# A change to a kernel

A Trainium2 kernel in raw Bass. Each change is traced through the code before it is run; then its result is given, and at the end why.

## The inputs

From the reference program:

~~~python
D_MODEL = 1024
BATCH = 1
SEQ = 1024
DEPTH = 2
ML_HEADS = 4
ML_DK = 64
ML_DV = 128
ML_CHUNK = 64
CONV_K = 4
GLA_HEADS = 4
GLA_DK = 64
GLA_DV = 128
GLA_CHUNK = 64
GLA_LOWRANK = 16
GLA_TAU = 16.0
ML_QK_W = ML_HEADS * ML_DK
ML_V_W = ML_HEADS * ML_DV
GLA_QK_W = GLA_HEADS * GLA_DK
GLA_V_W = GLA_HEADS * GLA_DV
AB_SPLITS = (2 * ML_QK_W, ML_V_W, ML_V_W, ML_HEADS, ML_HEADS, GLA_QK_W, GLA_QK_W, GLA_V_W, GLA_V_W, GLA_LOWRANK)
AB_IN = sum(AB_SPLITS)
AB_OUT = ML_V_W + GLA_V_W
SWA_Q_HEADS = 16
SWA_KV_HEADS = 2
SWA_HEAD_DIM = 64
SWA_GROUP = SWA_Q_HEADS // SWA_KV_HEADS
WINDOW = 128
ROT_DIM = SWA_HEAD_DIM // 4
ROPE_THETA = 500000.0
QKV_W = (SWA_Q_HEADS + 2 * SWA_KV_HEADS) * SWA_HEAD_DIM
N_GROUPS = 4
EXPERTS_PER_GROUP = 8
N_EXPERTS = N_GROUPS * EXPERTS_PER_GROUP
TOP_K = 2
D_FF_EXPERT = 512
MOE_BLOCK = 128
EPS = 1e-6
kernel_name = "hybrid_mlstm_gla_swa_hmoe"
F32 = jnp.float32
~~~

The reference program's inputs, by name, type and shape:

~~~text
x: float32 [1, 1024, 1024]
positions: int32 [1, 1024]
mix_norm: float32 [2, 1024]
ffn_norm: float32 [2, 1024]
final_norm: float32 [1024]
ab_w_in: float32 [1, 1024, 3096]
ab_conv_w: float32 [1, 4, 512]
ab_conv_b: float32 [1, 512]
ml_igate_b: float32 [1, 4]
ml_fgate_b: float32 [1, 4]
ml_head_norm: float32 [1, 512]
gla_w_lr_up: float32 [1, 16, 256]
gla_gate_b: float32 [1, 256]
gla_head_norm: float32 [1, 512]
ab_w_out: float32 [1, 1024, 1024]
swa_w_qkv: float32 [1, 1024, 1280]
swa_b_qkv: float32 [1, 1280]
swa_sinks: float32 [1, 16]
swa_w_o: float32 [1, 1024, 1024]
swa_b_o: float32 [1, 1024]
router_group_w: float32 [2, 1024, 4]
router_group_b: float32 [2, 4]
router_expert_w: float32 [2, 1024, 32]
router_expert_b: float32 [2, 32]
expert_w_gate: float32 [2, 32, 1024, 512]
expert_w_up: float32 [2, 32, 1024, 512]
expert_w_down: float32 [2, 32, 512, 1024]
~~~

## The kernel

This version passes the check below. Parts that the changes do not touch are left out, as marked.

~~~python
from contextlib import ExitStack
import concourse.bass as bass
from concourse import mybir
F32 = mybir.dt.float32
F32R = mybir.dt.float32r
I32 = mybir.dt.int32
U32 = mybir.dt.uint32
ALU = mybir.AluOpType
ACT = mybir.ActivationFunctionType
AX = mybir.AxisListType
ds = bass.ds
P = 128
BANK = 512
EPS = 1e-6
NEG = -1e30
ML_HEADS, GLA_HEADS, DK, DV = 4, 4, 64, 128
CONV_K = 4
LOWRANK = 16
# ... lines 19 to 25 left out
def bc(ap, axis, n):
    a = ap.unsqueeze(axis)
    shape = list(a.shape)
    shape[axis] = n
    return a.broadcast_to(shape)
# ... lines 31 to 41 left out
    def sb(self, name, shape, dtype=F32):
        return self.ctx.enter_context(self.nc.sbuf_tensor(f"{self.prefix}_{name}", shape, dtype))
# ... lines 44 to 46 left out
        self.sems.append(self.nc.alloc_semaphore(f"{self.prefix}_{name}"))
        return self.sems[-1]
class Stage:
# ... lines 50 to 55 stand in the diff
FAR = 99.0
class Routing:
    def __init__(self, mem):
# ... lines 59 to 61 left out
        small = mem.sb("choice", [P, 8])
        self.g_top, self.g_idx, self.idx, self.g_flags = small[:, 0:1], small[:, 1:2], small[:, 2:3], small[:, 4:8]
# ... lines 64 to 67 left out
        self.both, self.before = (exact[:, at:at + 128].rearrange("p (t e) -> p t e", t=4) for at in (768, 896))
# ... lines 69 to 97 left out
        last = v.tensor_scalar(R.before[:, 0], R.hot[:, 0, 0], 0.0, None, ALU.mult)
    else:
        last = v.tensor_tensor(R.before[:, t % 4], R.before[:, (t - 1) % 4].bitcast(F32), R.both[:, (t - 1) % 4].bitcast(F32), ALU.add)
    return last
def rank_tokens(mm, c, R, logits, t, ranks):
    mm(ranks, c["tri_strict"][:], R.both[:, t % 4], start=True, stop=False)
    return mm(ranks, c["ones_exact"][:], R.before[:, t % 4], start=False, stop=True)
def take_ranks(v, R, t, ranks):
    return v.tensor_tensor(R.work, R.hot[:, t % 2], bc(ranks, 1, 2), ALU.mult)
def mark_places(v, dve, c, R, t):
    v.tensor_reduce(R.place, R.work, AX.X, ALU.add)
    v.tensor_tensor(R.valued, R.hot[:, t % 2], bc(c["value"][:, :, t], 2, N_EXPERTS), ALU.mult)
    dve.drain()
    v.tensor_tensor(R.reached, bc(R.place, 2, LEVELS + 1), bc(c["limits"][:], 1, 2), ALU.is_ge)
    dve.drain()
    v.tensor_tensor(R.level, R.reached[:, :, 0:LEVELS], R.reached[:, :, 1:], ALU.subtract)
# ... lines 114 to 116 left out
    for k in range(2):
        v.tensor_tensor(R.block_hot[:, k], bc(R.level[:, k], 2, N_EXPERTS), bc(R.valued[:, k], 1, LEVELS), ALU.mult)
# ... lines 119 to 121 left out
        last = v.tensor_scalar(R.slot_hot[:, k], c["iota"][:], R.slot[:, k:k + 1], None, ALU.is_equal)
# ... lines 123 to 125 left out
        last = mm(entered, R.slot_hot[:, k], R.block_hot[:, k].rearrange("p l n -> p (l n)"), start=(k == 0), stop=(k == 1))
# ... lines 127 to 148 left out
def split_tensor(mem, name, shape):
    return mem.sb(f"{name}_hi", shape, F32R), mem.sb(f"{name}_lo", shape, F32R)
# ... lines 151 to 165 left out
def experts(nc, keeper, c, A, layer, R, logits, weight, u_rows, y_rows, raw, raw_ready, over, after, ahead):
# ... lines 167 to 171 left out
    with ExitStack() as ctx:
        mem = Memory(nc, ctx, f"exp{layer}", keeper)
        two = lambda name, shape, dt=F32: [mem.sb(f"{name}{j}", shape, dt) for j in range(2)]
# ... lines 175 to 179 left out
        weighted, tiles = layer == 1, 8 if layer == 1 else 1
# ... lines 181 to 183 left out
        (last_hi, last_lo), hot = split_tensor(mem, "last", [P, 1024]), mem.sb("hot", [P, 8, P], F32R)
# ... lines 185 to 193 left out
        zeroed, shifted, powered, diag_made, spread = (mem.sem(x) for x in ("zeroed", "shifted", "powered", "diag_made", "spread"))
# ... lines 195 to 265 left out
        def tensor(pe):
# ... lines 267 to 271 left out
                    last = nc.tensor.transpose(x_turned[:, k], x_rows[j][:, k * P:(k + 1) * P], c["ident"][:])
# ... lines 273 to 301 left out
                    last = nc.tensor.transpose(hid_turned[:, k], hid[:, k * P:(k + 1) * P], c["ident"][:])
                last.then_inc(hid_turned_s, 1)
            x_diag = [last_parts[:, half * BANK:(half + 1) * BANK] for half in range(2)]
            def spread_weights():
                pe.wait_ge(diag_made, 1)
                for half in range(2):
                    last = nc.tensor.matmul(y_out[:, half * BANK:(half + 1) * BANK], c["ones"][:],
                                            x_diag[half], start=True, stop=True)
# ... lines 310 to 314 left out
                    last = nc.tensor.transpose(x_turned[:, k], x_rows[0][:, k * P:(k + 1) * P], c["ident"][:])
# ... lines 316 to 338 left out
        def scalar(act):
            def make_hi(unit):
                act.wait_ge(raw_ready[raw_slot(unit)], loaded_count(unit))
                act.wait_ge(unit_done, number(unit) + 1)
                nc.scalar.activation(split[split_slot(unit)][0][:], raw[raw_slot(unit)][:], ACT.Copy).then_inc(hi_ready, 1)
            def x_high(e):
                act.wait_ge(x_turned_s, e + 1)
                nc.scalar.activation(x_hi[:], x_turned[:], ACT.Copy).then_inc(x_hi_s, 1)
# ... lines 347 to 350 left out
            def hid_high(e):
                act.wait_ge(hid_turned_s, e + 2)
                nc.scalar.activation(hid_hi[:], hid_turned[:], ACT.Copy).then_inc(hid_hi_s, 1)
            def copy_y(e, j, down_unit):
                act.wait_ge(unit_done, done_count(down_unit))
                act.wait_ge(y_free, e + 1)
                nc.scalar.activation(y[j][:], y_out[:], ACT.Copy).then_inc(y_copied, 1)
            over.scalar(act)
            act.wait_ge(shifted, 1)
            nc.scalar.activation(g_shift[:], g_shift[:], ACT.Exp)
            nc.scalar.activation(top[:, 1], top[:, 1], ACT.Exp).then_inc(powered, 1)
            for half, (turned, done) in enumerate(((first_turned, first_hi), (x_turned_s, x_hi_s))):
                act.wait_ge(turned, 1)
                nc.scalar.activation(x_hi[:, 4 * half:4 * half + 4], x_turned[:, 4 * half:4 * half + 4], ACT.Copy).then_inc(done, 1)
# ... lines 365 to 394 left out
            nc.scalar.activation(last_hi[:], y_out[:], ACT.Copy, scale=w_slot[:] if weighted else 1.0).then_inc(last_hi_made, 1)
# ... lines 396 to 398 left out
        def vector(dve):
# ... lines 400 to 402 left out
            def make_lo(unit):
                dve.wait_ge(hi_ready, number(unit) + 1)
                hi, lo = split[split_slot(unit)]
                nc.vector.tensor_tensor(lo[:], raw[raw_slot(unit)][:], hi[:].bitcast(F32), ALU.subtract).then_inc(lo_ready[split_slot(unit)], 1)
            def x_low(e):
                dve.wait_ge(x_hi_s, e + 1)
                nc.vector.tensor_tensor(x_lo[:], x_turned[:], x_hi[:].bitcast(F32), ALU.subtract).then_inc(x_cols_s, 1)
# ... lines 410 to 414 left out
            def hid_low(e):
                dve.wait_ge(hid_hi_s, e + 1)
                nc.vector.tensor_tensor(hid_lo[:], hid_turned[:], hid_hi[:].bitcast(F32), ALU.subtract).then_inc(hid_cols_s, 1)
# ... lines 418 to 422 left out
            v.tensor_tensor(g_shift[:], logits[:, :, 0:4], bc(g_top[:], 2, 4), ALU.subtract).then_inc(shifted, 1)
            make_lo((-1, 8))
            make_lo((-1, 9))
            for half, (made, done) in enumerate(((first_hi, first_lo), (x_hi_s, x_cols_s))):
                part = slice(4 * half, 4 * half + 4)
                dve.wait_ge(made, 1)
                v.tensor_tensor(x_lo[:, part], x_turned[:, part], x_hi[:, part].bitcast(F32), ALU.subtract).then_inc(done, 1)
# ... lines 430 to 447 left out
            if weighted:
                dve.drain()
                v.tensor_tensor(last_parts[:].rearrange("p (t n) -> p t n", t=8), bc(c["ident"][:], 1, 8), bc(w_last[:], 2, P), ALU.mult)\
                    .then_inc(diag_made, 1)
# ... lines 452 to 513 left out
def experts_over(nc, keeper, c, A, layer, R, u_rows, y_rows):
# ... lines 515 to 518 left out
    with ExitStack() as ctx:
        mem = Memory(nc, ctx, f"over{layer}", keeper)
        mem.sb("first", [P, 3 * 2048])
# ... lines 522 to 531 left out
        def each_block(engine, body, first=None, last=None):
# ... lines 533 to 574 left out
                    last = nc.tensor.transpose(x_turned[:, k], x_rows[:, k * P:(k + 1) * P], c["ident"][:])
# ... lines 576 to 584 left out
                    last = nc.tensor.transpose(hid_turned[:, k], hid[:, k * P:(k + 1) * P], c["ident"][:])
# ... lines 586 to 593 left out
        def scalar(act):
            def body(b, e):
# ... lines 596 to 599 left out
                nc.scalar.activation(y[:], y_out[:], ACT.Copy).then_inc(s["y_copied"], 1)
# ... lines 601 to 615 left out
def load_first_units(sp, A, layer, raw, raw_ready, slots=range(6)):
    for m, (name, e) in enumerate((("expert_w_gate", 0), ("expert_w_up", 0), ("expert_w_gate", 1))):
        src = A[name][layer, e].rearrange("(p a k) n -> a p k n", p=P, a=2)
        for half in range(2):
# ... lines 620 to 650 left out
def make_constants(nc, mem, A):
    c = {}
    for name, shape, dt in (
        ("ident", [P, P], F32), ("tri", [P, P], F32), ("tri_strict", [P, P], F32R), ("ones_exact", [P, P], F32R),
        ("tri_gla", [P, P], F32), ("causal_add", [P, P], F32), ("last_row", [P, P], F32),
        ("swa_add", [P, 2, P], F32),
        ("iota", [P, P], F32), ("token2", [P, 8], F32), ("eps", [P, 1], F32), ("sums", [P, 8], F32),
# ... lines 658 to 664 stand in the diff
    params = [("mix_gain0", A["mix_norm"][0], 8), ("mix_gain1", A["mix_norm"][1], 8), ("ml_gain", A["ml_head_norm"][0], 4), ("gla_gain", A["gla_head_norm"][0], 4),
              ("conv_b", A["ab_conv_b"][0], 4)] + [(f"conv_w{j}", A["ab_conv_w"][0, j], 4) for j in range(CONV_K)]
    params += [(f"ffn_gain{layer}", A["ffn_norm"][layer], 8) for layer in range(2)]
    at, row_loads = 0, []
# ... lines 669 to 673 left out
        at += n
    loads = [
        (c["gate_bias"][:, 0:4], broadcast_row(A["ml_igate_b"][0], P)),
# ... lines 677 to 683 stand in the diff
        loads.append((c["router_b"][:, layer, 4:36], broadcast_row(A["router_expert_b"][layer], P)))
# ... lines 685 to 691 stand in the diff
    pool.drain()
    down, up = ([[-1, P]], 1), ([[1, P]], -1)
    for name, (pattern, step), op, fill in (
        ("ident", down, ALU.not_equal, 1.0), ("tri", up, ALU.is_ge, 0.0),
        ("tri_gla", up, ALU.is_ge, 0.0), ("causal_add", down, ALU.is_ge, NEG),
# ... lines 697 to 699 left out
    nc.gpsimd.affine_select(out=c["last_row"][:], in_=c["last_row"][:], pattern=[[0, P]], compare_op=ALU.is_gt,
                            fill=1.0, base=P - 1, channel_multiplier=-1)
    for slot, (pattern, step), op in ((0, up, ALU.is_gt), (1, down, ALU.is_ge)):
        part = c["swa_add"][:, slot]
# ... lines 704 to 706 left out
    nc.gpsimd.tensor_tensor(c["tri_strict"][:], c["tri"][:], c["ident"][:], ALU.subtract)
# ... lines 708 to 715 left out
def layer0(nc, c, A, h, row_loads, const_loads, logits, router, gate_rows, u_rows, R, raw_ring, ring_ready, ahead):
    T, SLOTS, RAW, UNITS = 8, 3, 3, 9
    with ExitStack() as ctx:
        ahead.place(nc, 0, None)
        mem = Memory(nc, ctx, "l0")
# ... lines 721 to 728 stand in the diff
        with ExitStack() as under:
            first = Memory(nc, under, "l0r")
            first.sb("pad", [P, 8, 1024])
            w_raw = first.sb("w_raw", [P, 8, 1024])
        w_hi, w_lo = split_tensor(mem, "w", [P, 8, 1024])
        with ExitStack() as under:
            first = Memory(nc, under, "l0w")
            raw = [first.sb(f"raw{j}", [P, BANK]) for j in range(RAW)]
            unit_hi, unit_lo = split_tensor(first, "unit", [P, UNITS, BANK])
            stage = [first.sb(f"stage{j}", [P, BANK]) for j in range(2)]
        att, k_rows, k_end_rows = mem.sb("att", [P, BANK]), mem.sb("k_rows", [P, 4 * DK]), mem.sb("k_end_rows", [P, 4 * DK])
# ... lines 740 to 745 left out
        o_hi, o_lo = split_tensor(mem, "o", [P, 8, P])
        gain_row, r_cols = mem.sb("gain_row", [P, 1024]), mem.sb("r_cols", [P, 8, P])
        s_even.append(mem.sb("s_even1", [P, 2, DV]))
        k_end.append(mem.sb("k_end1", [P, 2, P]))
        prob, prob_t = mem.sb("prob", [P, BANK]), mem.sb("prob_t", [P, BANK])
        at_gqk = 4 * (CONV_K - 1 + 1024)
# ... lines 752 to 758 stand in the diff
        z_log = grow.rearrange("p a t -> p (a t)")
        chunks = lambda x: x.rearrange("p (k n) -> p k n", n=P)
        heads = lambda x: x.rearrange("p (h t) -> p h t", h=4)
        small = lambda name, n=4: mem.sb(name, [P, T, n])
# ... lines 763 to 765 left out
        if_rows = part_of(0, 8)
        fabs, lexp, logf, bcum, r, top, m_prev, big_m, carried, m_last = (part_of(64 + 32 * j, 4) for j in range(10))
        neg_m, floor, s_inter, k_weight, decay = (small(x) for x in ("neg_m", "floor", "s_inter", "k_weight", "decay"))
        mean, shift, den, den_intra, inv = (small(x) for x in ("mean", "shift", "den", "den_intra", "inv"))
        spread, rstd = small("spread", 8), small("rstd", 8)
        decay_p, g_exp = small("decay_p", 2), mem.sb("g_exp", [P, 2, 16])
        state = mem.sb("state", [P, 2, DV + 1])
        root, scale, square = mem.sb("root", [P, T]), mem.sb("scale", [P, T]), c["causal_add"]
        pairs = [mem.ps(f"pair{j}", [P, 1024]) for j in range(4)]
        bank = lambda n: pairs[n // 2][:, (n % 2) * BANK:(n % 2 + 1) * BANK]
        x_turned = [chunks(pairs[2 + j][:]) for j in range(2)]
        EVEN, ODD, C_, AB = (bank(n) for n in (4, 5, 6, 7))
        by_row_half = pairs[2][:].rearrange("p (o w a n) -> p o w a n", o=2, w=2, a=2)
# ... lines 779 to 784 stand in the diff
        counted = bank(1)[:, 0:N_EXPERTS]
        MIXED = T - 2
        out_bank = lambda u, half: Q_ if u < MIXED else (C_, AB)[half]
        sum_bank = lambda u, b: P_ if u < MIXED or (u, b) == (MIXED, 1) else ODD if (u, b) == (T - 1, 0) else EVEN
        row_bank = lambda u, half: Q_ if (u, half) < (MIXED - 1, 1) else bank(1 - half)
        by_bank = lambda t: pairs[1 if t == 0 else 0][:].rearrange("p (o m) -> p o m", o=2)
        inter_of = lambda t: by_bank(t)[:, :, 0:2 * (DV + 1)].rearrange("p o (a n) -> p a o n", a=2)
# ... lines 792 to 798 stand in the diff
                 "states_made", "s_odd_made", "s_even_made", "ml_made", "comb_made", "state_made", "gla_made", "gla_copied",
                 "ml_scaled", "shifts_made", "spread_done", "rstd_made", "rows_scaled", "rows_gated", "w_hi_made", "w_lo_made", "gain_ready", "router_ready",
# ... lines 801 to 806 left out
        w_in_small = A["ab_w_in"][0].rearrange("(k p) n -> p k n", p=P)
        w_out = A["ab_w_out"][0].rearrange("(k p) n -> k p n", p=P)
        x_tiles = A["x"][0].rearrange("(t p) d -> t p d", p=P)
        SLABS, IF0, LR0 = (0, 1544, 1024, 2568, 512, 2056), 1536, 3080
        GATES, VALUES, N, GROUPS = 16, 32, 48, 24
        value = lambda t, mixer, a, b: h[:, t, mixer * BANK + a:mixer * BANK + b]
        span = lambda t: slice(P * t, P * (t + 1))
        place = lambda i: (i + 5) % UNITS
        taken_after = lambda n: n if n <= GATES else n - (VALUES - GATES)
        with nc.Block() as block:
            @block.sync
# ... lines 818 to 825 stand in the diff
                            sp.wait_ge(s["unit_lo_made"], i - RAW + 1)
                        col = SLABS[i // 8]
                        sp.dma_start(raw[i % RAW][:], w_in[i % 8, :, col:col + BANK]).then_inc(raw_ready[i % RAW], 16)
                def keep_gates(first, end):
                    for n in range(first, end):
                        t, mixer = n % 8, (n - GATES) // 8
# ... lines 832 to 837 stand in the diff
                keep_gates(16, 22)
                load_units(27, 35)
# ... lines 840 to 881 left out
                for j, n in enumerate((3, 3, 2)):
                    sp.wait_ge(stored[j], 16 * n)
                sp.wait_ge(s["consts_ready"], 16 * len(const_loads))
            @block.gpsimd
# ... lines 886 to 907 stand in the diff
                pool.wait_ge(s["unit_lo_made"], N)
                g.memset(att[:], 0.0)
                g.memset(state[:], 0.0)
                g.memset(s_even[0][:], 0.0).then_inc(s["states_clear"], 1)
                def end_keys(t):
# ... lines 913 to 921 left out
                    for a in range(2):
                        last = g.tensor_tensor(by_chunk(k_end[t % 2][:])[:, a], by_chunk(gqk[:, 2:4, span(t)])[:, a], bc(g_exp[:, a, 2 * t:2 * t + 2], 2, GLA_CHUNK), ALU.mult)
# ... lines 924 to 928 left out
                g.tensor_tensor(router[:], router[:], bc(c["ffn_gain0"], 2, 36), ALU.mult).then_inc(s["router_scaled"], 1)
# ... lines 930 to 937 left out
            def _(pe):
                mm = nc.tensor.matmul
                pe.wait_ge(s["filled"], 1)
                def turn_x(t):
                    pe.wait_ge(s["rows_made"], t + 1)
                    if t >= 2:
                        pe.wait_ge(s["u_lo_made"], t - 1)
                    for k in range(8):
# ... lines 946 to 958 stand in the diff
                    if k == 0:
                        if g == 0:
                            pe.wait_ge(s["u_lo_made"], 4)
                        if g == 1:
                            pe.wait_ge(s["small_copied"], 2)
# ... lines 964 to 975 left out
                    for j in range(2):
                        out = bank(2 * (g % 2) + j)
                        for n, (w, u) in enumerate(((unit_hi, u_hi), (unit_hi, u_lo), (unit_lo, u_hi))):
                            if slab < 2:
                                half, m = quarter // 2, 2 * (quarter % 2) + j
                                last = mm(out, w[:, at, m * P:(m + 1) * P], u[:, 4 * half:4 * half + 4, k], start=(k == 0 and n == 0), stop=(k == 7 and n == 2))
                            else:
                                last = mm(out, u[:, 2 * quarter + j, k], w[:, at], start=(k == 0 and n == 0), stop=(k == 7 and n == 2))
                        if k == 7:
                            last.then_inc(s["made"], 1)
                    if quarter == 3 and k < 7:
# ... lines 987 to 994 stand in the diff
                        pe.wait_ge(s["consts_ready"], 16 * len(const_loads))
                    if i >= 2:
                        pe.wait_ge(s["z_min"], i - 1)
                    for j in range(2):
                        last = mm(bank(6 + i % 2)[:, 256 * j:256 * j + 256], lowrank[:, span(2 * i + j)], c["lr_up"][:], start=True, stop=True)
                    last.then_inc(s["z_made"], 1)
                def cumulate():
# ... lines 1002 to 1011 stand in the diff
                    pe.wait_ge(s["r_made"], 1)
                    if i >= 2:
                        pe.wait_ge(s["sums_taken"], i - 1)
                    for j in range(4):
                        last = mm(bank(4 + i % 2)[:, P * j:P * (j + 1)], log_alpha[:, 4 * half + j, pair * P:(pair + 1) * P], c["tri_gla"][:], start=True, stop=True)
                    last.then_inc(s["sums_made"], 1)
                def carry(t):
                    pe.wait_ge(s["m_made"], t + 1)
                    pe.wait_ge(s["spread_taken"], T)
                    mm(bank(6)[:, 0:4], c["last_row"][:], carried[:, t], start=True, stop=True).then_inc(s["m_carried"], 1)
                def last_m():
                    pe.wait_ge(s["big_m_made"], 1)
                    mm(bank(7)[:, 0:32], c["last_row"][:], big_m[:].rearrange("p t h -> p (t h)"), start=True, stop=True).then_inc(s["last_made"], 1)
                def scores(t):
# ... lines 1026 to 1032 left out
                    for a in range(2):
                        for half in range(2):
                            part = slice(DK * half, DK * (half + 1))
                            mm(ml_scores[:, half, a], qk[part, a, span(t)], qk[part, 2 + a, span(t)], start=True, stop=True)
                        for half in range(2):
                            part = slice(DK * half, DK * (half + 1))
                            last = mm(gla_scores[:, half, a], gqk[part, 2 + a, span(t)], gqk[part, a, span(t)], start=True, stop=True)
                    last.then_inc(s["scored"], 1)
                def turn_keys(t):
# ... lines 1042 to 1046 left out
                    for a in range(2):
                        nc.tensor.transpose(C_[:, a * P:(a + 1) * P], qk[:, 2 + a, span(t)], c["ident"][:])
                    for a in range(2):
                        last = nc.tensor.transpose(C_[:, 256 + a * P:256 + (a + 1) * P], k_end[t % 2][:, a], c["ident"][:])
                    last.then_inc(s["k_turned"], 1)
                def turn_prob(t):
                    pe.wait_ge(s["prob_made"], t + 1)
                    pe.wait_ge(s["k_end_copied"], t + 1)
                    for j in range(4):
                        last = nc.tensor.transpose(C_[:, j * P:(j + 1) * P], prob[:, j * P:(j + 1) * P], c["ident"][:])
                    last.then_inc(s["prob_turned"], 1)
                def states(t):
# ... lines 1059 to 1068 left out
                    for head in range(4):
                        a, half = head // 2, head % 2
                        mm(U[DK * half:DK * (half + 1), a, 0:DV], k_rows[:, head * DK:(head + 1) * DK], value(t, 0, head * DV, (head + 1) * DV), start=True, stop=True)
                    for a in range(2):
                        mm(U[:, a, DV:DV + 1], k_rows[:, a * P:(a + 1) * P], c["ones"][:, 0:1], start=True, stop=True)
                    for a in range(2):
                        for low in range(2):
                            part = slice(DK * low, DK * (low + 1))
                            for half in range(2):
                                head = 2 * a + half
# ... lines 1079 to 1127 left out
                        last = nc.tensor.transpose(out_bank(u, half)[:, (k % 4) * P:(k % 4 + 1) * P], h[:, u, k * P:(k + 1) * P], c["ident"][:])
# ... lines 1129 to 1161 left out
                        last = nc.tensor.transpose(row_bank(u, half)[:, (k % 4) * P:(k % 4 + 1) * P], h[:, u, k * P:(k + 1) * P], c["ident"][:])
# ... lines 1163 to 1176 left out
                def rank(t):
                    pe.wait_ge(s["chosen"], t + 1)
                    rank_tokens(mm, c, R, logits, t, ranks_at(t)).then_inc(s["ranked"], 1)
                def enter(t):
                    pe.wait_ge(s["marked"], t + 1)
                    enter_tokens(mm, R, entered_at(t)).then_inc(s["entered"], 1)
                def count():
                    mm(counted, c["ones_exact"][:], R.both[:, (T - 1) % 4], start=True, stop=False)
                    mm(counted, c["ones_exact"][:], R.before[:, (T - 1) % 4], start=False, stop=True).then_inc(s["counted"], 1)
# ... lines 1186 to 1272 left out
                nc.tensor.transpose(bank(0)[:, 0:60], c["channel_rows"][:], c["ident"][0:60, 0:60]).then_inc(s["by_channel_turned"], 1)
# ... lines 1274 to 1313 left out
            def _(act):
# ... lines 1315 to 1317 left out
                act.wait_ge(s["filled"], 1)
# ... lines 1319 to 1323 left out
                def u_high(t):
                    act.wait_ge(s["turned_u"], t + 1)
                    a.activation(u_hi[:, t], x_turned[t % 2], ACT.Copy).then_inc(s["u_hi_made"], 1)
                def unit_high(i):
# ... lines 1328 to 1335 left out
                    a.activation(unit_hi[:, place(i)], raw[i % RAW][:], ACT.Copy, scale=c["mix_gain0"][:, i % 8:i % 8 + 1]).then_inc(s["unit_hi_made"], 1)
                def copy_small(half):
                    act.wait_ge(s["small_made"], half + 1)
# ... lines 1339 to 1346 stand in the diff
                def silu(m):
                    act.wait_ge(s["summed"], m + 1)
                    a.activation(qk[:, m, 0:1024], acc, ACT.Silu).then_inc(s["activated"], 1)
                def decays(i):
                    pair, half = i // 2, i % 2
                    act.wait_ge(s["sums_made"], i + 1)
                    cols_i = slice(half * BANK, (half + 1) * BANK)
                    a.activation(grow[:, pair, cols_i], bank(4 + i % 2), ACT.Exp)
                    a.activation(shrink[:, pair, cols_i], bank(4 + i % 2), ACT.Exp, scale=-1.0)
                    a.activation(g_exp[:, pair, 8 * half:8 * half + 8], bank(4 + i % 2).rearrange("p (c t) -> p c t", t=GLA_CHUNK)[:, :, GLA_CHUNK - 1],
                                 ACT.Exp).then_inc(s["sums_taken"], 1)
                def gate(n):
# ... lines 1359 to 1361 left out
                    a.activation(stage[n % 2][:], bank(n % 4), (ACT.Sigmoid, ACT.Silu)[(n - GATES) // 8]).then_inc(s["gated"], 1)
# ... lines 1363 to 1388 left out
                act.wait_ge(s["if_made"], 1)
                a.activation(fabs[:], if_rows[:, :, 4:8], ACT.Abs)
# ... lines 1391 to 1394 left out
                a.activation(lexp[:], lexp[:], ACT.Ln, bias=1.0).then_inc(s["gates_log"], 1)
                a.activation(z_log, z_log, ACT.Ln, bias=1.0).then_inc(s["z_logged"], 1)
# ... lines 1397 to 1431 left out
                def copy_k_end(t):
# ... lines 1433 to 1435 left out
                    a.activation(k_end_rows[:], C_[:, 256:512], ACT.Copy).then_inc(s["k_end_copied"], 1)
                def copy_prob(t):
# ... lines 1438 to 1440 left out
                    a.activation(prob_t[:], C_, ACT.Copy).then_inc(s["prob_copied"], 1)
                def w_high(k):
                    act.wait_ge(w_ready[k], 16)
                    a.activation(w_hi[:, k], w_raw[:, k], ACT.Copy, scale=c["y_gain"][:, k:k + 1]).then_inc(s["w_hi_made"], 1)
# ... lines 1445 to 1451 left out
                def copy_gla(t):
                    act.wait_ge(s["gla_made"], t + 1)
                    a.activation(value(t, 1, 0, BANK).rearrange("p (a o d) -> p o a d", a=2, o=2), gla_out, ACT.Copy).then_inc(s["gla_copied"], 1)
# ... lines 1455 to 1475 left out
                def out_high(u, half):
# ... lines 1477 to 1479 left out
                    a.activation(o_hi[:, 4 * half:4 * half + 4], chunks(out_bank(u, half)), ACT.Copy).then_inc(s["o_hi_made"], 1)
# ... lines 1481 to 1485 left out
                def router_cols(u, half):
# ... lines 1487 to 1489 left out
                    a.activation(r_cols[:, 4 * half:4 * half + 4], chunks(row_bank(u, half)), ACT.Copy).then_inc(s["r_cols_made"], 1)
                def scale_last_rows():
# ... lines 1492 to 1494 left out
                    a.activation(rows_b, rows_b, ACT.Copy, scale=scale[:, T - 1:T]).then_inc(s["last_rows_scaled"], 1)
# ... lines 1496 to 1541 left out
                for u in range(2):
                    act.wait_ge(ring_ready[u], 16)
                    a.activation(ahead.w_hi[u][:], raw_ring[u][:], ACT.Copy).then_inc(ahead.hi_ready, 1)
            @block.vector
            def _(dve):
# ... lines 1547 to 1555 left out
                def u_low(t):
                    dve.wait_ge(s["u_hi_made"], t + 1)
                    v.tensor_tensor(u_lo[:, t], x_turned[t % 2], u_hi[:, t].bitcast(F32), ALU.subtract).then_inc(s["u_lo_made"], 1)
                def unit_low(i):
                    dve.wait_ge(s["unit_hi_made"], i + 1)
                    v.scalar_tensor_tensor(unit_lo[:, place(i)], raw[i % RAW][:], c["mix_gain0"][:, i % 8:i % 8 + 1], unit_hi[:, place(i)].bitcast(F32),
                                           ALU.mult, ALU.subtract).then_inc(s["unit_lo_made"], 1)
                def take(n):
# ... lines 1564 to 1570 left out
                    v.tensor_copy(dst, bank(n % 4)).then_inc(s["taken"], 1)
# ... lines 1572 to 1581 left out
                def z_minimum(i):
                    dve.wait_ge(s["z_abs"], i + 1)
                    v.tensor_scalar(alpha_flat[:, BANK * i:BANK * (i + 1)], bank(6 + i % 2), 0.0, None, ALU.min).then_inc(s["z_min"], 1)
                def mask_r(t):
                    dve.wait_ge(s["spread_made"], t + 1)
                    v.tensor_tensor(shifted[:, t], heads(bank(6 + t % 2)), bc(c["causal_add"][:], 1, 4), ALU.add).then_inc(s["spread_taken"], 1)
                    dve.drain()
                    v.tensor_reduce(top[:, t], shifted[:, t], AX.X, ALU.max)
                def decay_keys(pair):
                    dve.wait_ge(s["sums_taken"], 2 * pair + 2)
                    v.tensor_tensor(gqk[:, pair], gqk[:, pair], grow[:, pair], ALU.mult)
                    last = v.scalar_tensor_tensor(gqk[:, 2 + pair], gqk[:, 2 + pair], DK ** -0.5, shrink[:, pair], ALU.mult, ALU.mult)
                    if pair == 1:
                        last.then_inc(s["decayed"], 1)
                def running_max(t):
                    if t == 0:
                        v.memset(m_prev[:, 0], NEG)
                    else:
                        dve.wait_ge(s["m_carried"], t)
                        v.tensor_copy(m_prev[:, t], bank(6)[:, 0:4])
# ... lines 1602 to 1608 left out
                v.tensor_copy(c["by_channel"][:], bank(0)[:, 0:60])
# ... lines 1610 to 1628 left out
                    if t >= 6:
                        take(t - 6)
                take(2)
# ... lines 1632 to 1638 stand in the diff
                z_minimum(1)
                for i in range(8, 16):
                    unit_low(i)
# ... lines 1642 to 1645 left out
                dve.wait_ge(s["gates_log"], 1)
                v.scalar_tensor_tensor(logf[:], if_rows[:, :, 4:8], 0.0, lexp[:], ALU.min, ALU.subtract).then_inc(s["logf_made"], 1)
# ... lines 1648 to 1650 left out
                dve.wait_ge(s["cum_made"], 1)
                v.tensor_copy(flat(bcum), bank(5)[:, 0:32])
                dve.drain()
                v.tensor_tensor(r[:], if_rows[:, :, 0:4], bcum[:], ALU.subtract).then_inc(s["r_made"], 1)
# ... lines 1655 to 1689 left out
                v.tensor_copy(flat(m_last), bank(7)[:, 0:32])
                v.tensor_scalar(neg_m[:], big_m[:], -1.0, None, ALU.mult)
                v.tensor_scalar(floor[:], carried[:], -1.0, None, ALU.mult)
                v.tensor_tensor(s_inter[:], m_prev[:], big_m[:], ALU.subtract)
                dve.drain()
                v.tensor_tensor(k_weight[:], r[:], m_last[:], ALU.subtract)
                v.tensor_tensor(decay[:], m_prev[:], m_last[:], ALU.subtract)
# ... lines 1697 to 1773 left out
                def w_low(k):
                    dve.wait_ge(s["w_hi_made"], k + 1)
                    v.scalar_tensor_tensor(w_lo[:, k], w_raw[:, k], c["y_gain"][:, k:k + 1], w_hi[:, k].bitcast(F32), ALU.mult, ALU.subtract).then_inc(s["w_lo_made"], 1)
                def out_low(u, half):
                    part = slice(4 * half, 4 * half + 4)
                    dve.wait_ge(s["o_hi_made"], 2 * u + half + 1)
                    v.tensor_tensor(o_lo[:, part], chunks(out_bank(u, half)), o_hi[:, part].bitcast(F32), ALU.subtract).then_inc(s["o_lo_made"], 1)
# ... lines 1781 to 1816 left out
                    last = v.scalar_tensor_tensor(logits[:, u], logits_at(u), scale[:, u:u + 1], c["router_b"][:, 0], ALU.mult, ALU.add)
# ... lines 1818 to 1916 left out
def layer1(nc, keeper, before, c, A, h, weight, y_rows, logits, router, u_rows, R, raw_ring, ring_ready, S, ahead):
    n_q, n_kv, half = Q_HEADS * HEAD_DIM, KV_HEADS * HEAD_DIM, ROT // 2
    n_qk, n_heads = n_q + n_kv, Q_HEADS + KV_HEADS
    GROUPS, PER, T = 4, 4, 8
# ... lines 1921 to 1923 left out
    with ExitStack() as ctx:
# ... lines 1925 to 1927 left out
            first.sb("before", [P, 5 * 2048])
# ... lines 1929 to 1963 left out
        u_hi, u_lo = ([chunks(split_work[first + 2 * j][:]) for j in range(2)] for first in (3, 4))
# ... lines 1965 to 2039 left out
        def sync(sp):
# ... lines 2041 to 2081 left out
            sp.wait_ge(s["r_made"], T)
# ... lines 2083 to 2085 left out
        def gpsimd(pool):
# ... lines 2087 to 2091 left out
            g.tensor_copy(first_mask[:, 1], c["swa_add"][:, 1]).then_inc(s["cleared"], 1)
# ... lines 2093 to 2116 left out
            g.tensor_tensor(router[:], router[:], bc(c["ffn_gain1"], 2, 36), ALU.mult).then_inc(s["router_scaled"], 1)
# ... lines 2118 to 2123 left out
        def tensor(pe):
# ... lines 2125 to 2129 left out
                    last = nc.tensor.transpose(turned[:, k], h[:, t, k * P:(k + 1) * P], c["ident"][:])
# ... lines 2131 to 2173 left out
                    last = nc.tensor.transpose(turned[:, k], q[:, 0, k * P:(k + 1) * P], c["ident"][:])
                last.then_inc(s["q_turned"], 1)
            def turn_k(t, dst):
# ... lines 2177 to 2179 left out
                nc.tensor.transpose(dst, q[:, t, n_q:n_qk], c["ident"][:]).then_inc(s["k_turned"], 1)
# ... lines 2181 to 2208 left out
                        last = nc.tensor.transpose(turned[:, 2 * i + b if n else i], p_of[:, i, b], c["ident"][:])
# ... lines 2210 to 2242 left out
                    last = nc.tensor.transpose(Q_[:, (k % 4) * P:(k % 4 + 1) * P], q[:, u, k * P:(k + 1) * P], c["ident"][:])
# ... lines 2244 to 2267 left out
                    last = nc.tensor.transpose(Q_[:, (k % 4) * P:(k % 4 + 1) * P], h[:, u, k * P:(k + 1) * P], c["ident"][:])
                last.then_inc(s["r_turned"], 1)
            def route_product(u, part=range(8)):
# ... lines 2271 to 2276 left out
                if k == 7:
                    last.then_inc(s["r_made"], 1)
# ... lines 2279 to 2342 left out
            pe.wait_ge(s["cleared"], 1)
# ... lines 2344 to 2367 left out
        def scalar(act):
# ... lines 2369 to 2374 left out
            def u_high(t):
# ... lines 2376 to 2378 left out
                a.activation(u_hi[t % 2], turned[:], ACT.Copy).then_inc(s["hi_made"], 1)
            def u_copy(t):
# ... lines 2381 to 2383 left out
                a.activation(u_cols, turned[:], ACT.Copy).then_inc(s["f_made"], 1)
            def w_o_high(k):
                act.wait_ge(w_ready[k // 2], 32)
                a.activation(w_hi[:, k], w_raw[:, k], ACT.Copy).then_inc(s["w_hi_made"], 1)
            def exponents(G):
                j = G % 3
                act.wait_ge(s["tops_made"], G + 1)
                for i in range(PER):
                    span = slice(i * 2 * P, (i + 1) * 2 * P)
                    a.activation(masked[j][:, span], masked[j][:, span], ACT.Exp, bias=neg_top[j][:, i:i + 1], accum_out=total[j][:, i:i + 1])
                a.activation(sink_part[j][:], sink_part[j][:], ACT.Exp).then_inc(s["prob_made"], 1)
            def copy_turned(G):
# ... lines 2396 to 2399 left out
                a.activation(prob_t[:, 0:n * P].rearrange("p (k q) -> p k q", k=n), turned[:, 0:n], ACT.Copy).then_inc(s["prob_copied"], 1)
            def out_high(u, half):
# ... lines 2402 to 2404 left out
                a.activation(o_hi[:, 4 * half:4 * half + 4], four(Q_), ACT.Copy).then_inc(s["o_hi_made"], 1)
# ... lines 2406 to 2410 left out
            def router_cols(u, half):
# ... lines 2412 to 2414 left out
                elif half == 0:
                    act.wait_ge(s["r_made"], u)
                a.activation(r_cols[:, 4 * half:4 * half + 4], four(Q_), ACT.Copy).then_inc(s["r_cols_made"], 1)
# ... lines 2418 to 2431 left out
            a.activation(q_cols[0], turned[:], ACT.Copy).then_inc(s["q_copied"], 1)
# ... lines 2433 to 2458 left out
            for u in range(2):
                act.wait_ge(ring_ready[u], 16)
                a.activation(ahead.w_hi[u][:], raw_ring[u][:], ACT.Copy).then_inc(ahead.hi_ready, 1)
        def vector(dve):
# ... lines 2463 to 2484 left out
            def w_o_low(k):
                dve.wait_ge(s["w_hi_made"], k + 5)
                v.tensor_tensor(w_lo[:, k], w_raw[:, k], w_hi[:, k].bitcast(F32), ALU.subtract).then_inc(s["w_split"], 1)
            def u_low(t):
                dve.wait_ge(s["hi_made"], t + 1)
                v.tensor_tensor(u_lo[t % 2], turned[:], u_hi[t % 2].bitcast(F32), ALU.subtract).then_inc(s["lo_made"], 1)
# ... lines 2491 to 2527 left out
            def take_out(G):
# ... lines 2529 to 2531 left out
                v.tensor_tensor(natural(q[:, n, OUT * g:OUT * (g + 1)]), natural(out[:, 0:OUT]),
                                bc(inv[G % 3][:].rearrange("p (o i) -> p i o", o=2), 3, HEAD_DIM), ALU.mult).then_inc(s["out_taken"], 1)
# ... lines 2534 to 2538 left out
            def out_low(u, half):
                part = slice(4 * half, 4 * half + 4)
                dve.wait_ge(s["o_hi_made"], 2 * u + half + 1)
                v.tensor_tensor(o_lo[:, part], four(Q_), o_hi[:, part].bitcast(F32), ALU.subtract).then_inc(s["o_lo_made"], 1)
# ... lines 2543 to 2557 left out
            def take_logits(u):
                dve.wait_ge(s["r_made"], u + 1)
# ... lines 2560 to 2563 left out
                last = v.scalar_tensor_tensor(logits[:, u], logit_out if u + 1 < T else last_logits, scale[:, u:u + 1], c["router_b"][:, 1], ALU.mult, ALU.add)
# ... lines 2565 to 2646 left out
def finish(nc, keeper, before, c, A, h, weight, y_rows, out, S):
    T, ACC, both = 8, 4, (2, 4, 6)
    with ExitStack() as ctx:
# ... lines 2650 to 2657 left out
        diag_made, summed, combined, rooted, gain_ready, made, stored = (
            mem.sem(x) for x in ("diag_made", "summed", "combined", "rooted", "gain_ready", "made", "stored"))
# ... lines 2660 to 2675 left out
        def tensor(pe):
            mm = nc.tensor.matmul
            def rows(t):
                if t == 0:
                    pe.wait_ge(diag_made, 1)
# ... lines 2681 to 2694 left out
        def scalar_early(act):
# ... lines 2696 to 2699 left out
            last.then_inc(diag_made, 1)
# ... lines 2701 to 2780 left out
~~~

## The check

Each version is built for the chip and then run in the instruction-level simulator with its race detector on. The run must end, and the outputs must be finite and agree with the reference within bounds. A version can fail by a data race, a semaphore race, a deadlock, NaN or inf, wrong values, a read of memory that it has not written, or a refusal by the build. The simulator fills memory that was never written with NaN and refuses most reads of bytes that still belong to an earlier tile.

## Change 1, to the kernel above

~~~diff
--- before.py
+++ after.py
@@ -50,6 +50,7 @@
     pass
 def broadcast_row(dram_row, n):
     return dram_row.rearrange("(a n) -> a n", a=1).broadcast_to([n, dram_row.shape[0]])
+LR_LOW, IF_HIGH, IF_LOW = 32, 64, 96
 LEVELS = 1024 // P
 TABLE = LEVELS * N_EXPERTS
 UNUSED = 4096
@@ -658,7 +659,7 @@
         ("far", [P, N_EXPERTS], F32), ("group_far", [P, N_EXPERTS], F32), ("value", [P, 2, 8], F32), ("limits", [P, LEVELS + 1], F32),
         ("by_channel", [P, 60], F32), ("channel_rows", [60, P], F32),
         ("gate_bias", [P, 8], F32), ("sinks", [P, Q_HEADS], F32),
-        ("lr_up", [LOWRANK + 1, GLA_HEADS * DK], F32), ("router_b", [P, 2, 36], F32),
+        ("lr_up", [LR_LOW + LOWRANK + 1, GLA_HEADS * DK], F32), ("router_b", [P, 2, 36], F32),
     ):
         c[name] = mem.sb(name, shape, dt)
     c["ones"] = c["ones_exact"][:].bitcast(F32)
@@ -677,7 +678,8 @@
         (c["gate_bias"][:, 4:8], broadcast_row(A["ml_fgate_b"][0], P)),
         (c["sinks"][:], broadcast_row(A["swa_sinks"][0], P)),
         (c["lr_up"][0:LOWRANK, :], A["gla_w_lr_up"][0]),
-        (c["lr_up"][LOWRANK:LOWRANK + 1, :], A["gla_gate_b"]),
+        (c["lr_up"][LR_LOW:LR_LOW + LOWRANK, :], A["gla_w_lr_up"][0]),
+        (c["lr_up"][LR_LOW + LOWRANK:LR_LOW + LOWRANK + 1, :], A["gla_gate_b"]),
     ]
     for layer in range(2):
         loads.append((c["router_b"][:, layer, 0:4], broadcast_row(A["router_group_b"][layer], P)))
@@ -685,7 +687,7 @@
     return c, row_loads, loads
 def fill_patterns(nc, c, pool):
     for name, value in (("ident", 0.0), ("eps", EPS), ("ones_exact", 1.0), ("tri", 1.0), ("tri_gla", 1.0 / GLA_TAU),
-                        ("causal_add", 0.0), ("last_row", 0.0), ("swa_add", 0.0)):
+                        ("causal_add", 0.0), ("last_row", 0.0), ("swa_add", 0.0), ("lr_up", 0.0)):
         nc.gpsimd.memset(c[name][:].bitcast(F32), value)
     nc.gpsimd.iota(c["iota"][:], pattern=[[1, P]], base=0, channel_multiplier=0, allow_small_or_imprecise_dtypes=True)
     nc.gpsimd.iota(c["token2"][:], pattern=[[2 * P, 8]], base=0, channel_multiplier=2, allow_small_or_imprecise_dtypes=True)
@@ -721,8 +723,8 @@
         arena = mem.sb("arena", [P, 4 * (CONV_K - 1 + 1024) + 4096])
         with ExitStack() as under:
             first = Memory(nc, under, "l0s")
-            small_raw = first.sb("small_raw", [P, 8, 40])
-            small_hi, small_lo = split_tensor(first, "small", [P, 8, 40])
+            small_raw = first.sb("small_raw", [P, 8, 2, 32])
+            small_both = first.sb("small_both", [P, 8, 2, 2, 32], F32R)
         shifted = mem.sb("shifted", [P, T, 4, P])
         with ExitStack() as under:
             u_hi, u_lo = split_tensor(Memory(nc, under, "l0u"), "u", [P, T, 8, P])
@@ -752,7 +754,7 @@
         qk = arena[:, 0:at_gqk].rearrange("p (m t) -> p m t", m=4)
         gqk = arena[:, at_gqk:].rearrange("p (m t) -> p m t", m=4)
         rows, junk = [gqk[:, j] for j in range(2)], gqk[:, 2]
-        if_cols, lowrank = h[32:40, 0], h[0:LOWRANK + 1, 0]
+        small_cols, lowrank = h[0:IF_LOW + 8, 0], h[0:LR_LOW + LOWRANK + 1, 0]
         alpha_flat = h[:, 1:3].rearrange("p a t -> p (a t)")
         log_alpha = alpha_flat.rearrange("p (t c) -> p t c", t=T)
         grow, shrink, acc = h[:, 3:5], h[:, 5:7], h[:, 7]
@@ -779,6 +781,7 @@
         ml_scores, gla_scores, gla_out = by_row_half[:, :, 0], by_row_half[:, :, 1], by_row_half[:, :, 0]
         chunk_states = [x[:, 256:512] for x in (EVEN, ODD)]
         P_, Q_ = bank(2), bank(3)
+        if_turned = bank(5)[:, 0:T * (IF_LOW + 8 - IF_HIGH)].rearrange("p (t n) -> p t n", t=T)
         ranks_at = lambda t: (Q_ if t + 1 < T else bank(0))[:, 64:64 + N_EXPERTS]
         entered_at = lambda t: (Q_ if t + 1 < T else C_)[:, 128:128 + TABLE]
         logits_at = lambda u: (Q_ if u < T - 2 else P_)[:, 0:36]
@@ -792,7 +795,7 @@
         U_of = lambda t: by_bank(t)[:, :, 2 * (DV + 1):3 * (DV + 1)]
         names = ("rows_ready", "consts_ready", "filled", "by_channel_turned", "by_channel_made", "small_ready", "small_split", "rooted", "rows_made", "turned_u",
                  "u_hi_made", "u_lo_made", "small_made", "small_copied", "unit_hi_made", "unit_lo_made", "unit_done", "made", "taken", "gated",
-                 "cleared", "if_turned", "if_made", "gates_log", "logf_made", "cum_made", "r_made", "diag_made", "z_made", "z_abs", "z_min", "z_logged",
+                 "cleared", "if_turned", "if_made", "gates_log", "logf_made", "cum_made", "r_made", "z_made", "z_abs", "z_min", "z_logged",
                  "la_made", "spread_made", "spread_taken", "sums_made", "sums_taken", "m_made", "m_carried", "big_m_made", "last_made", "neg_made", "exp_made",
                  "shift_made", "summed", "activated", "decayed", "states_clear",
                  "scored", "prob_made", "prob_turned", "prob_copied", "att_masked", "k_end_made", "k_turned", "k_rows_made", "k_end_copied",
@@ -818,8 +821,8 @@
             def _(sp):
                 for dst, src in row_loads:
                     sp.dma_start(dst, src).then_inc(s["rows_ready"], 16)
-                sp.dma_start(small_raw[:, :, 0:LOWRANK], w_in_small[:, :, LR0:LR0 + LOWRANK]).then_inc(s["small_ready"], 16)
-                sp.dma_start(small_raw[:, :, 32:40], w_in_small[:, :, IF0:IF0 + 8]).then_inc(s["small_ready"], 16)
+                sp.dma_start(small_raw[:, :, 0, 0:LOWRANK], w_in_small[:, :, LR0:LR0 + LOWRANK]).then_inc(s["small_ready"], 16)
+                sp.dma_start(small_raw[:, :, 1, 0:8], w_in_small[:, :, IF0:IF0 + 8]).then_inc(s["small_ready"], 16)
                 def load_units(first, end):
                     for i in range(first, end):
                         if i >= RAW:
@@ -832,6 +835,7 @@
                         sp.wait_ge(s["gated"], n - GATES + 1)
                         sp.dma_start(gate_rows[t * P:(t + 1) * P, mixer * BANK:(mixer + 1) * BANK], stage[n % 2][:]).then_inc(gates_kept[n % 2], 16)
                 load_units(0, 3)
+                sp.wait_ge(s["filled"], 1)
                 for dst, src in const_loads:
                     sp.dma_start(dst, src).then_inc(s["consts_ready"], 16)
                 load_units(3, 27)
@@ -886,22 +890,24 @@
             def _(pool):
                 g = nc.gpsimd
                 fill_patterns(nc, c, pool)
-                g.memset(small_raw[:, :, LOWRANK:32], 0.0)
+                g.memset(small_raw[:, :, 0, LOWRANK:32], 0.0)
+                g.memset(small_raw[:, :, 1, 8:32], 0.0)
                 g.memset(qk[:, :, 0:CONV_K - 1], 0.0)
                 pool.drain()
                 pool.sem_inc(s["filled"], 1)
                 pool.wait_ge(s["small_ready"], 32)
                 pool.wait_ge(s["by_channel_made"], 1)
-                g.tensor_tensor(small_raw[:], small_raw[:], bc(c["mix_gain0"], 2, 40), ALU.mult)
+                by_kind = small_raw[:].rearrange("p k a n -> p (k a) n")
+                small_hi, small_lo = (small_both[:].rearrange("p k a s n -> p (k a) s n")[:, :, part] for part in range(2))
+                by_gain = small_raw[:].rearrange("p k a n -> p k (a n)")
+                g.tensor_tensor(by_gain, by_gain, bc(c["mix_gain0"], 2, 64), ALU.mult)
                 pool.drain()
-                g.tensor_scalar(small_hi[:], small_raw[:], 1.0, None, ALU.mult)
+                g.tensor_scalar(small_hi, by_kind, 1.0, None, ALU.mult)
                 pool.drain()
-                g.tensor_tensor(small_lo[:], small_raw[:], small_hi[:].bitcast(F32), ALU.subtract).then_inc(s["small_split"], 1)
+                g.tensor_tensor(small_lo, by_kind, small_hi.bitcast(F32), ALU.subtract).then_inc(s["small_split"], 1)
+                pool.drain()
                 pool.wait_ge(s["rows_made"], 1)
-                g.memset(lowrank, 1.0).then_inc(s["cleared"], 1)
-                pool.wait_ge(s["r_made"], 1)
-                g.tensor_tensor(shifted[:].rearrange("p t h s -> p (t h) s"), bc(c["ident"][:], 1, 32),
-                                bc(r[:].rearrange("p t h -> p (t h)"), 2, P), ALU.mult).then_inc(s["diag_made"], 1)
+                g.memset(small_cols[LR_LOW:IF_HIGH], 1.0).then_inc(s["cleared"], 1)
                 pool.wait_ge(s["z_logged"], 1)
                 pool.wait_ge(s["z_min"], 4)
                 g.tensor_tensor(alpha_flat, alpha_flat, z_log, ALU.subtract).then_inc(s["la_made"], 1)
@@ -946,13 +952,13 @@
                         last = nc.tensor.transpose(x_turned[t % 2][:, k], rows[t % 2][:, k * P:(k + 1) * P], c["ident"][:])
                     last.then_inc(s["turned_u"], 1)
                 def small_product(half):
-                    out = bank((2, 4)[half])[0:40]
+                    out = bank((2, 4)[half])
                     if half == 0:
                         pe.wait_ge(s["small_split"], 1)
                     pe.wait_ge(s["u_lo_made"], 4 * half + 4)
                     for k in range(8):
-                        for n, (w, u) in enumerate(((small_hi, u_hi), (small_hi, u_lo), (small_lo, u_hi))):
-                            last = mm(out, w[:, k], u[:, 4 * half:4 * half + 4, k], start=(k == 0 and n == 0), stop=(k == 7 and n == 2))
+                        for n, u in enumerate((u_hi, u_lo)):
+                            last = mm(out, small_both[:, k].rearrange("p a s n -> p (a s n)"), u[:, 4 * half:4 * half + 4, k], start=(k == 0 and n == 0), stop=(k == 7 and n == 1))
                     last.then_inc(s["small_made"], 1)
                 def group_part(g, k):
                     slab, quarter = g // 4, g % 4
@@ -987,8 +993,9 @@
                         last.then_inc(s["unit_done"], 1)
                 def turn_if():
                     pe.wait_ge(s["small_copied"], 4)
+                    rows_ = slice(IF_HIGH, IF_LOW + 8)
                     for t in range(T):
-                        last = nc.tensor.transpose(bank(5)[:, 8 * t:8 * t + 8], if_cols[:, span(t)], c["ident"][32:40, 32:40])
+                        last = nc.tensor.transpose(if_turned[:, t], small_cols[rows_, span(t)], c["ident"][rows_, rows_])
                     last.then_inc(s["if_turned"], 1)
                 def z_pair(i):
                     if i == 0:
@@ -1002,10 +1009,12 @@
                     pe.wait_ge(s["logf_made"], 1)
                     mm(bank(5)[:, 0:32], c["tri"][:], logf[:].rearrange("p t h -> p (t h)"), start=True, stop=True).then_inc(s["cum_made"], 1)
                 def spread_r(t):
-                    pe.wait_ge(s["diag_made"], 1)
+                    pe.wait_ge(s["r_made"], 1)
                     if t >= 2:
                         pe.wait_ge(s["spread_taken"], t - 1)
-                    mm(bank(6 + t % 2), c["ones"][:], shifted[:, t], start=True, stop=True).then_inc(s["spread_made"], 1)
+                    for head in range(4):
+                        last = nc.tensor.transpose(bank(6 + t % 2)[:, span(head)], bc(r[:, t, head], 1, P), c["ident"][:])
+                    last.then_inc(s["spread_made"], 1)
                 def sum_alpha(i):
                     pair, half = i // 2, i % 2
                     pe.wait_ge(s["la_made"], 1)
@@ -1339,8 +1348,8 @@
                     if half == 0:
                         act.wait_ge(s["cleared"], 1)
                     x = bank((2, 4)[half])
-                    a.activation(lowrank[0:LOWRANK, half * BANK:(half + 1) * BANK], x[0:LOWRANK], ACT.Copy).then_inc(s["small_copied"], 1)
-                    a.activation(if_cols[:, half * BANK:(half + 1) * BANK], x[32:40], ACT.Copy).then_inc(s["small_copied"], 1)
+                    for rows_ in (slice(0, LR_LOW + LOWRANK), slice(IF_HIGH, IF_LOW + 8)):
+                        a.activation(small_cols[rows_, half * BANK:(half + 1) * BANK], x[rows_], ACT.Copy).then_inc(s["small_copied"], 1)
                 def z_magnitude(i):
                     act.wait_ge(s["z_made"], i + 1)
                     a.activation(z_log[:, BANK * i:BANK * (i + 1)], bank(6 + i % 2), ACT.Abs).then_inc(s["z_abs"], 1)
@@ -1632,7 +1641,9 @@
                 take(3)
                 dve.wait_ge(s["if_turned"], 1)
                 dve.wait_ge(s["consts_ready"], 16 * len(const_loads))
-                v.tensor_tensor(if_rows[:], bank(5)[:, 0:64].rearrange("p (t g) -> p t g", t=T), bc(c["gate_bias"][:], 1, T), ALU.add).then_inc(s["if_made"], 1)
+                v.tensor_tensor(if_rows[:], if_turned[:, :, 0:8], bc(c["gate_bias"][:], 1, T), ALU.add)
+                dve.drain()
+                v.tensor_tensor(if_rows[:], if_turned[:, :, IF_LOW - IF_HIGH:], if_rows[:], ALU.add).then_inc(s["if_made"], 1)
                 take(4)
                 take(5)
                 z_minimum(0)
~~~

### Trace

1. Hunks in order.
- Constants `LR_LOW, IF_HIGH, IF_LOW = 32, 64, 96`.
- `lr_up` goes from 17 to 49 partitions, 1024 bytes each.
- The const loads put the weight at rows 0:16 and 32:48, and the bias at row 48.
- `fill_patterns` also zeroes `lr_up`.
- `small_raw` becomes [P,8,2,32]; one `small_both` [P,8,2,2,32] replaces hi and lo.
- `if_cols` gives way to `small_cols = h[0:104, 0]`, and `lowrank` is `h[0:49, 0]`.
- `if_turned` is bank 5, columns 0:320.
- Semaphore `diag_made` goes.
- The small DMAs are re-aimed; SP waits for `filled` before the const loads.
- The pool block is rewritten, without the diagonal.
- `small_product` writes 128 partitions in two passes.
- `turn_if` transposes 40 rows; `spread_r` transposes broadcasts of `r`.
- ACT copies 48 and 40 rows; DVE sums two parts into `if_rows`.

2. Space. `small_raw` takes 8*64*4 = 2048 bytes and `small_both` 8*128*4 = 4096, 6144 together. They sit in the `under` stack, whose place `shifted` (16384 bytes) takes afterwards, so the peak does not move. `lr_up` keeps its bytes per partition.

3. Is every byte of `small_raw` written before the multiply? DMA writes `[:, :, 0, 0:16]` and `[:, :, 1, 0:8]`; the memsets write 16:32 and 8:32. The sets are disjoint and complete. `pool.wait_ge(s["small_ready"], 32)` asks for the full count of both DMAs, and `pool.drain()` follows the memsets. `by_gain` is [P,8,64] and the broadcast gain is [P,8,64]. `by_kind` is [P,16,32] (k stride 64, a stride 32, mergeable). The view of `small_both` merges k stride 128 with a stride 64 and picks s, giving [P,16,32] with row step 64. Drains stand between multiply, hi and lo. The last one increments `small_split`, for which PE waits.

4. Product layout. Flattening `a s n` gives output partitions 0:32 low-rank hi, 32:64 low-rank lo, 64:96 gate hi, 96:128 gate lo. The output is [128,512] in bank 2, then bank 4, one bank each. With `u_hi` and `u_lo`, `start` is at k=0,n=0 and `stop` at k=7,n=1: 16 matmuls. Their four partial products sum to the full product once hi and lo rows are added; the extra lo*lo term only adds accuracy. Padding columns are zero, so rows 16:32 and 72:96 are written zeros, not NaN.

5. Do the wider writes meet another user of banks 2 or 4? Bank 4 belongs to `x_turned[0]`; half 1 waits `u_lo_made` >= 8, after the last DVE read of it. In `group_part`, g=1 uses banks 2 and 3 and waits `small_copied` >= 2. The ACT loop still increments twice per half, so 2 means both copies of half 0 and 4 both of half 1.

6. Copies and memset in `h`. Pool writes ones to partitions 32:64 after `rows_made` and increments `cleared`; ACT waits for `cleared` at half 0 before copying rows 0:48 and 64:104. Rows 32:48 are therefore overwritten in order, while row 48 stays 1.0. The starts 0, 32 and 64 with 48, 32 and 40 partitions stay inside the memory. The newly used rows of `h[:, 0]` hold the x tile earlier, and `rows_made` reaches ACT through `cleared`. Later value writes into `h[:, 0]` cover the same columns as the old slices; the waits there are left out.

7. `z_pair` multiplies `lowrank` [49, 128] with `lr_up` [49, 256]. Row by row: 0:16 hi times weight, 16:32 zeros times zeros, 32:48 lo times weight, 48 ones times bias. This is the intended sum. Could the memset of `lr_up` strike after its loads? SP now has `sp.wait_ge(s["filled"], 1)` before the const loads, and pool increments `filled` after its drain. Pool waits on nothing before that, and SP has only issued row loads, small loads and `load_units(0, 3)`, whose `i >= RAW` guard is false for 0..2. No cycle forms. The consts count uses `len(const_loads)`, which grows with the list.

8. `turn_if`: in each of 8 trips, input [40,128] at partition 64 and identity `[64:104, 64:104]`, both starting at 64, which is a legal row start. The output is [128,40] at columns 40t; the last ends at 320, inside 512. PE waits `small_copied` >= 4, which follows the reads of `x_turned` in bank 5.

9. DVE takes `if_turned[:, :, 0:8]` plus bias, drains, then adds columns 32:40 (`IF_LOW - IF_HIGH` is 32, dimension 40, so eight columns). Each instruction has one PSUM tensor input, within the PSUM limit the Trainium skill gives for VectorE ("PSUM — Partial Sum Buffer"). `if_made` rides on the second. `cumulate` rewrites bank 5 only after `logf_made`, produced by DVE after both reads.

10. `spread_r`: `bc(r[:, t, head], 1, P)` is [P,P] with step 0. Its transpose gives out[i, j] = r[j], in columns `span(head)`, 0:128 to 384:512. That is what ones times the diagonal gave. PE waits `r_made`, incremented on the DVE instruction that writes `r`. Does dropping `diag_made` lose an order for banks 6 and 7? The old chain was `r_made`, pool, `diag_made`; the pool part waited for nothing of banks 6 or 7, so the order against `z_min` still comes through `r_made`. For t=2, `spread_taken` >= 1 frees bank 6; for t=7, >= 6 frees bank 7. A zero step in a transpose input is a plain free-dimension access pattern; the Trainium skill states no bar for fp32.

11. `shifted` is now first written by `mask_r(t)`, after `spread_made`, before `tensor_reduce` reads it. PE's reads of `small_both` in the same bytes precede `spread_made` in PE order, and pool's accesses precede `small_split`. So the overlay is ordered.

12. Pool no longer waits `r_made` before `la`. That instruction waits `z_logged` and `z_min` >= 4, its own inputs. `sum_alpha`, which overwrites banks 4 and 5, has its own `pe.wait_ge(s["r_made"], 1)`, protecting the DVE read of `bcum`. Later pool memsets wait `unit_lo_made` of N. No printed line of layer 0 still uses `diag_made`, `if_cols` or the old layer-level hi and lo names.

13. Weighing: no fault emerged. The riskiest new access is PE's broadcast transpose of `r`, closed by `pe.wait_ge(s["r_made"], 1)`; next is the `lr_up` load over the memset, closed by SP's wait on `filled`. Residual risk lies in a builder rule for the zero-step operand and in waits among the left-out lines. The forecast is a pass.

Verdict before the run: it passes the check (chance of passing: 85 in 100).

### Result

The version passed the check. It also gave the right result on a Trainium2 chip.

## Why change 1 passed

A near version failed with a data race:

~~~text
PsumBankConflict: PSUM bank conflict (core 0): PE WRITE(l0_pair2) and the earlier PE WRITE(l0_pair2) both use PSUM bank 5, partitions 0-31, and nothing orders them: the earlier instruction is PE instruction #249 and engine PE is only synchronized with PE instructions through #193. PSUM collision: two Tensor Engine matmuls from different row tiles (stationary operands at SBUF partitions 64 and 96, tiling mode 32x128) write the same PSUM bank quadrant (partitions 0-127 and 0-127) without ordering. The PE array runs different row tiles of one tiling mode concurrently; on trn2 this is NRT error 1004 (PSUM_COLLISION) at 4 or more fp32 columns per matmul and silently wrong sums at 1-2 columns.
[cut]
~~~

From that version to this one:

~~~diff
--- before.py
+++ after.py
@@ -782,4 +782,5 @@
         chunk_states = [x[:, 256:512] for x in (EVEN, ODD)]
         P_, Q_ = bank(2), bank(3)
+        if_turned = bank(5)[:, 0:T * (IF_LOW + 8 - IF_HIGH)].rearrange("p (t n) -> p t n", t=T)
         ranks_at = lambda t: (Q_ if t + 1 < T else bank(0))[:, 64:64 + N_EXPERTS]
         entered_at = lambda t: (Q_ if t + 1 < T else C_)[:, 128:128 + TABLE]
@@ -993,7 +994,7 @@
                 def turn_if():
                     pe.wait_ge(s["small_copied"], 4)
-                    for part, row in enumerate((IF_HIGH, IF_LOW)):
-                        for t in range(T):
-                            last = nc.tensor.transpose(bank(5)[:, 64 * part + 8 * t:64 * part + 8 * t + 8], small_cols[row:row + 8, span(t)], c["ident"][row:row + 8, row:row + 8])
+                    rows_ = slice(IF_HIGH, IF_LOW + 8)
+                    for t in range(T):
+                        last = nc.tensor.transpose(if_turned[:, t], small_cols[rows_, span(t)], c["ident"][rows_, rows_])
                     last.then_inc(s["if_turned"], 1)
                 def z_pair(i):
@@ -1641,7 +1642,7 @@
                 dve.wait_ge(s["if_turned"], 1)
                 dve.wait_ge(s["consts_ready"], 16 * len(const_loads))
-                v.tensor_tensor(if_rows[:], bank(5)[:, 0:64].rearrange("p (t g) -> p t g", t=T), bc(c["gate_bias"][:], 1, T), ALU.add)
+                v.tensor_tensor(if_rows[:], if_turned[:, :, 0:8], bc(c["gate_bias"][:], 1, T), ALU.add)
                 dve.drain()
-                v.tensor_tensor(if_rows[:], bank(5)[:, 64:128].rearrange("p (t g) -> p t g", t=T), if_rows[:], ALU.add).then_inc(s["if_made"], 1)
+                v.tensor_tensor(if_rows[:], if_turned[:, :, IF_LOW - IF_HIGH:], if_rows[:], ALU.add).then_inc(s["if_made"], 1)
                 take(4)
                 take(5)
~~~

The easiest place to break is `turn_if`, where PE fills bank 5 with eight transposes. All eight read `small_cols[rows_, span(t)]` with `rows_ = slice(IF_HIGH, IF_LOW + 8)`, partitions 64:104. They therefore share one start and one row tile, and they write separate 40-column parts of `if_turned`, ending at column 320 of 512. DVE adds the hi and lo columns afterwards.

The near version looped `for part, row in enumerate((IF_HIGH, IF_LOW))` and transposed 8 rows from partition 64, then 8 from partition 96, all into `bank(5)[:, 64 * part + 8 * t:64 * part + 8 * t + 8]`. Its message names those starts, "tiling mode 32x128", bank 5 and two PE writes that nothing orders. The instruction #249 that it names is the earlier write; the printed lines do not tell which transpose that is. Disjoint columns did not help.

The deciding rule is in the message and in the Trainium skill's "PSUM — Partial Sum Buffer": TensorE writes from different row tiles must not meet in one bank and quadrant at the same time. At 8 columns the message predicts error 1004; no chip run of the near version is shown.

The trace in hindsight. The forecast was right. The numbers hold on recount: 6144 bytes in step 2, 16 matmuls in step 4, column 320 in step 8, `spread_taken` >= 6 at t=7 in step 10.

Step 8 covers the place that mattered but only partly closes it: it checks the start, the columns and the waits, and never asks whether successive PE writes to bank 5 come from one row tile.

Step 6's statement that `h[:, 0]` held "the x tile earlier" rests on left-out lines, as does step 10's order of the later `z_min` reads. The pass settles the builder doubt about the zero-step transpose input; the chip run gave the right result too.

To carry over. When a change splits PE work over operands at different start partitions, check that writes of one tiling mode into one PSUM bank and quadrant come from one row tile or are ordered by a wait or an explicit drain; disjoint columns and PE queue order are not enough.
